# A change to a kernel

A Trainium2 kernel in raw Bass. Each change is traced through the code before it is run; then its result is given, and at the end why.

## The inputs

From the reference program:

~~~python
D_MODEL = 1024
BATCH = 1
SEQ = 256
DEPTH = 2
GRID_W = 64
HEAD_DIM = 64
N_HEADS_TOTAL = D_MODEL // HEAD_DIM
GROUP_HEADS = N_HEADS_TOTAL // 4
GROUP_KV_HEADS = GROUP_HEADS // 2
GQA_GROUP = GROUP_HEADS // GROUP_KV_HEADS
MIX_WIDTH = 4 * GROUP_HEADS * HEAD_DIM
ROPE_THETA = 10000.0
NORM_EPS = 1e-6
Q_BLOCK = 128
NEG_INF = -1e30
NA_WIN_ROWS = 8
NA_WIN_COLS = 16
MLA_Q_RANK = D_MODEL // 4
MLA_KV_RANK = D_MODEL // 8
MLA_NOPE = HEAD_DIM
MLA_ROPE = HEAD_DIM // 2
MLA_V = HEAD_DIM
SW_WINDOW = 128
D_FF = 2816
CONV_W = 3
SPLIT_SIZES = (
    GROUP_HEADS * HEAD_DIM, GROUP_HEADS * HEAD_DIM, GROUP_HEADS * HEAD_DIM,
    MLA_Q_RANK, MLA_KV_RANK, MLA_ROPE,
    GROUP_HEADS * HEAD_DIM, GROUP_KV_HEADS * HEAD_DIM, GROUP_KV_HEADS * HEAD_DIM,
    GROUP_HEADS * HEAD_DIM, GROUP_KV_HEADS * HEAD_DIM, GROUP_KV_HEADS * HEAD_DIM,
)
IN_COLS = sum(SPLIT_SIZES)
HEAD_DIM_2 = D_MODEL // 16
SB_HEADS = 6
ML_HEADS = 6
SG_GROUPS = 4
IN_WIDTH = sum(IN_SIZES)
def setup_inputs(seed=0):
    out = dict(first_inputs(seed))
    for name, value in second_inputs(seed + 1).items():
        if name != "x":
            out[name + "_2"] = value
    return out
def setup_inputs(seed=0):
    import zlib
    import numpy as np
    out = dict(_drawn_inputs(seed))
    spreads = {}
    factors = {'mla_q_gain': 2.866,
     'ax_q_gain': 3.139,
     'ax_k_gain': 3.065,
     'sw_sink': 8.0,
     'conv_b': 4.167,
     'norm1_g_2': 4.338,
     'sb_qn_g_2': 8.0,
     'sb_kn_g_2': 8.0,
     'ml_conv_b_2': 8.0,
     'ml_i_b_2': 64.0,
     'sg_vn_g_2': 8.0,
     'sg_b_2': 8.0,
     'out_g_2': 5.346,
     'norm2_g_2': 8.0}
    for name, (base, spread) in spreads.items():
        noise = np.random.default_rng([zlib.crc32(name.encode()), seed]).standard_normal(out[name].shape)
        drawn = base * np.exp(spread * noise) if base else spread * noise
        out[name] = jnp.asarray(drawn.astype(out[name].dtype))
    for name, factor in factors.items():
        out[name] = (out[name] * factor).astype(out[name].dtype)
    return out
~~~

## The kernel

This version passes the check below. Parts that the changes do not touch are left out, as marked.

~~~python
from collections import namedtuple
from contextlib import ExitStack
import numpy as np
import concourse.bass as bass
from concourse import mybir
F32 = mybir.dt.float32
F32R = mybir.dt.float32r
BF16 = mybir.dt.bfloat16
U32 = mybir.dt.uint32
ALU = mybir.AluOpType
ACT = mybir.ActivationFunctionType
AX = mybir.AxisListType.X
P = 128
T = 256
NT = T // P
D = 1024
KD = D // P
L = 2
# ... lines 19 to 34 left out
PH = 8
TOPK = 16
NKEY = 128
# ... lines 38 to 43 left out
CONST, NCONST = plan_of([("ident", P), ("iota", P), ("tril_t", P), ("suffix", P), ("ones", P)])
# ... lines 45 to 48 left out
def build(nc, a, out, dbg=None, blocks=(1, 2)):
    with ExitStack() as ctx:
        sb = lambda name, shape, dt=F32: ctx.enter_context(nc.sbuf_tensor(name, shape, dt))
        X = sb("X", [P, NT, D])
        CON = sb("CON", [P, NCONST])
        ZERO = sb("ZERO", [P, 512], BF16)
        STAT = sb("STAT", [P, 192])
        HALF = sb("HALF", [P, 64])
        GAINS = sb("GAINS", [P, 5, L, KD])
        ARENA_N = 45824
        HT_AT = ARENA_N
# ... lines 60 to 62 left out
        bank = [ctx.enter_context(nc.psum_tensor(f"bank{i}", [P, 512], F32)) for i in range(8)]
# ... lines 64 to 67 left out
        def S(name):
            if name not in semaphores:
                semaphores[name] = nc.alloc_semaphore(name, row_loaded[-1].num + 1 + len(semaphores))
                numbers_used.add(semaphores[name].num)
            return semaphores[name]
# ... lines 73 to 76 left out
        def view(ap, *dims, off=0):
            return bass.AP(ap.tensor, ap.offset + off, [list(ap.ap[0])] + [list(d) for d in dims])
# ... lines 79 to 85 left out
        ident = const("ident")
# ... lines 87 to 115 left out
        def rope(dve, x1, x2, y1, y2, cos, sin, t1, t2):
            tt = nc.vector.tensor_tensor
            dve.drain()
            tt(t1, x1, cos, ALU.mult)
            tt(t2, x2, sin, ALU.mult)
            dve.drain()
            tt(y1, t1, t2, ALU.subtract)
            dve.drain()
            tt(t1, x2, cos, ALU.mult)
            tt(t2, x1, sin, ALU.mult)
            dve.drain()
            return tt(y2, t1, t2, ALU.add)
# ... lines 128 to 132 left out
        def post_norm(turn, done, out_bank, gain, gain_sem, mg, junk):
# ... lines 134 to 152 left out
            def dve(dve):
# ... lines 154 to 163 left out
                for t in range(NT):
                    dve.wait_ge(S(tag + "_rstd"), before_x + t + 1)
                    nc.vector.scalar_tensor_tensor(X[:, t, :], mg[:, t, :], rstd[:, t:t + 1], X[:, t, :],
# ... lines 167 to 174 left out
        def pre_norm(tag, x_ready, l, which, xn, banks_read=None, first=4, turn=0):
            ss = STAT[:, 120:122]
            before_t, before_k = NT * turn, KD * turn
            def gain(k):
                return GAINS[:, which, l, k:k + 1]
            def act_squares(act):
                for t in range(NT):
                    if x_ready:
                        act.wait_ge(*x_ready(t))
                    nc.scalar.activation(xn[:, t, :], X[:, t, :], ACT.Square, scale=D ** -0.5,
                                         accum_out=ss[:, t:t + 1]).then_inc(S(tag + "_squares"), 1)
            def act_high(act):
                for k in range(KD):
                    act.wait_ge(S(tag + "_turned"), before_k + k + 1)
                    nc.scalar.mul(HT_HI[:, k, :], bank[(k + first) % 8][:, 0:T], gain(k)).then_inc(S(tag + "_hi"), 1)
# ... lines 190 to 196 left out
            def dve_scale(dve):
                for t in range(NT):
                    dve.wait_ge(S(tag + "_rstd"), before_t + t + 1)
                    nc.vector.tensor_scalar(xn[:, t, :], X[:, t, :], ss[:, t:t + 1], None, ALU.mult
# ... lines 201 to 206 left out
            def pe(pe):
                for t in range(NT):
                    pe.wait_ge(S(tag + "_xn"), before_t + t + 1)
                    for k in range(KD):
                        if banks_read and t == 0 and k == 4:
                            banks_read(pe)
                        last = nc.tensor.transpose(bank[(k + first) % 8][:, t * P:(t + 1) * P],
                                                   xn[:, t, k * P:(k + 1) * P], ident)
# ... lines 215 to 218 left out
        def ring_linear(tag, w_view, raw_at, unit_at, chunks, ring):
# ... lines 220 to 235 left out
            def high(act, n):
# ... lines 237 to 241 left out
                nc.scalar.copy(unit(n)[0], raw(n)).then_inc(S(tag + "_hi"), 1)
# ... lines 243 to 262 left out
        def gated_ffn(tag, l, at, x_low):
# ... lines 264 to 342 left out
            def act_split_up(act, s, j, turn):
                act.wait_ge(s_(f"up_loaded{s}"), turn)
                act.wait_ge(s_("up_used"), j)
                for u in range(4):
                    nc.scalar.copy(up_hi[s][u], up_raw[s][:, u, :]).then_inc(s_("up_hi"), 1)
            def act_split_down(act, s, j, turn):
                act.wait_ge(s_(f"down_loaded{s}"), turn)
                act.wait_ge(s_("down_used"), j)
                for n in range(2):
                    nc.scalar.copy(down_hi[s][n], down_raw[s][:, n, :]).then_inc(s_("down_hi"), 1)
# ... lines 353 to 357 left out
            def act(act, fill):
                def take_u(s, j, j0):
                    act.wait_ge(s_("up_used"), j + 2)
                    act.wait_ge(s_("us_free"), j)
                    nc.scalar.copy(us[s], view(bank[4 + s][:, :], (T, 2), (1, T)))
# ... lines 363 to 449 left out
        def first_layers():
# ... lines 451 to 480 left out
            xn = shaped(post_gain_at + 2 * D, NT, D)
# ... lines 482 to 506 left out
            def mixing(l):
# ... lines 508 to 577 left out
                def act(act):
                    junk = shaped(mixed_at + 1600, 256)
                    def taken(c):
                        n0, w = in_chunks[c]
                        act.wait_ge(S(f"in1_{l}_used"), KD * (c + 1))
                        for t in range(NT):
                            last = nc.scalar.copy(z[:, t, n0:n0 + w], in_bank(c, t)[:, 0:w])
# ... lines 585 to 595 left out
                    def lat_scaled():
                        act.wait_ge(s_("lat_rstd"), 1)
                        for t in range(NT):
                            nc.scalar.mul(lat[:, t, 0:256], z[:, t, B_CQ:B_CQ + 256], ssB[:, t:t + 1])
                            nc.scalar.mul(lat[:, t, 256:384], z[:, t, B_CKV:B_CKV + 128], ssB[:, 2 + t:3 + t]
                                          ).then_inc(s_("lat_ready"), 1)
                    def lat_turned():
                        act.wait_ge(s_("lat_params"), 48)
                        for i in range(3):
                            act.wait_ge(s_("lat_turned"), i + 1)
                            nc.scalar.mul(latT[:, i, :], bank[i][:, 0:T], mla_gain[:, i:i + 1]).then_inc(s_("latT_ready"), 1)
                    def lat_up(t):
                        act.wait_ge(s_("lat_up"), 2 * t + 1)
                        nc.scalar.mul(qb[:, t, :], bank[t][:, 0:384], 96 ** -0.5)
                        act.wait_ge(s_("lat_up"), 2 * t + 2)
                        both = lambda off: view(bank[2 + t][:, :], (P, 4), (1, HD), off=off)
                        nc.scalar.copy(view(kvb[:, t, :], (P, 4), (1, HD), off=HD), both(HD))
                        nc.scalar.copy(view(kb[:, t, :], (96, 4), (1, HD)), both(0)).then_inc(s_("up_ready"), 1)
                    def high_parts(g0, g1):
                        for g in range(g0, g1):
                            n = groups[g][1]
                            act.wait_ge(s_("qk_turned"), g + 1)
                            nc.scalar.copy(qk_hi[0:n, g, :], bank[g % 4][0:n, 0:T]).then_inc(s_("qk_hi"), 1)
# ... lines 619 to 630 left out
                    def out_turned(h):
# ... lines 632 to 634 left out
                        nc.scalar.copy(pT[:, h % 2, :, :], view(bank[2 + h % 2][:, :], (T, 2), (1, T))
                                       ).then_inc(s_("att_probsT"), 1)
                    def high_part(pair):
                        act.wait_ge(s_("att_values"), 2 * pair + 2)
                        nc.scalar.copy(HT_HI[:, pair, :], bank[4 + pair % 2][:, 0:T]).then_inc(s_("att_hi"), 1)
# ... lines 640 to 675 left out
                def dve(dve):
                    tt = nc.vector.tensor_tensor
# ... lines 678 to 709 left out
                    def axial_scaled():
# ... lines 711 to 713 left out
                        tt(view(sq, (384, NT), (HD, 6), (1, HD)), view(cqk, (IN1, NT), (HD, 6), (1, HD)),
                           view(ssC, (6, NT), (1, 6), (0, HD)), ALU.mult)
                        dve.drain()
                        tt(c_in, sq, view(ax_gain, (0, NT), (1, 384)), ALU.mult)
# ... lines 718 to 722 left out
                    def low_parts(g0, g1):
                        for g in range(g0, g1):
                            n = groups[g][1]
                            dve.wait_ge(s_("qk_hi"), g + 1)
                            tt(qk_lo[0:n, g, :], bank[g % 4][0:n, 0:T], qk_hi[0:n, g, :], ALU.subtract
# ... lines 728 to 802 left out
                def pe(pe):
                    def lat_turned():
                        pe.wait_ge(s_("lat_ready"), NT)
                        for i in range(3):
                            for t in range(NT):
                                last = nc.tensor.transpose(bank[i][:, t * P:(t + 1) * P], lat[:, t, i * P:(i + 1) * P], ident)
# ... lines 809 to 819 left out
                    def turn_groups(g0, g1):
# ... lines 821 to 829 left out
                        for g in range(g0, g1):
# ... lines 831 to 833 left out
                            for t in range(NT):
                                last = nc.tensor.transpose(bank[g % 4][0:n, t * P:(t + 1) * P], src(t), ident)
# ... lines 836 to 852 left out
                    def turn(h):
# ... lines 854 to 857 left out
                        for t in range(NT):
                            for k in range(2):
                                last = nc.tensor.transpose(bank[2 + h % 2][:, k * T + t * P:k * T + (t + 1) * P],
                                                           p_sb[:, h % 3, t, k * P:(k + 1) * P], ident)
# ... lines 862 to 918 left out
            def feeding(l):
                out, up_down, mixed = out_linear[l], ffn[l], mixings[l]
                out_bank = [[bank[2 * c + t] for c in range(2)] for t in range(NT)]
                after_mix = post_norm(2 * l, out.done, out_bank, mix_post, f"mix_post_{l}", xn, junk)
                mid = pre_norm("norm", after_mix.x_ready, l, 1, xn, after_mix.banks_read, turn=2 * l + 1)
                after_ffn = post_norm(2 * l + 1, up_down.done, up_down.out_bank, ffn_post, f"ffn_post_{l}",
                                      xn, junk)
                if l + 1 < L:
                    following = in_linear[l + 1]
                    pre = pre_norm("norm", after_ffn.x_ready, l + 1, 0, xn, after_ffn.banks_read, turn=2 * l + 2)
# ... lines 929 to 986 left out
            pre = pre_norm("norm", lambda t: (S(f"x_loaded{t}"), 16), 0, 0, xn)
            with nc.Block() as b:
                @b.sync
                def _(sp):
                    for t in range(NT):
                        sp.dma_start(X[:, t, :], a["x"][0, t * P:(t + 1) * P, :]).then_inc(S(f"x_loaded{t}"), 16)
                    sp.dma_start(CON[:, :], a["consts"][:, :]).then_inc(S("consts_loaded"), 16)
                    sp.dma_start(GAINS[:, :, :, :], a["norm_gains"]).then_inc(S("gains_loaded"), 16)
# ... lines 995 to 1038 left out
        def second_layers():
            RING_AT, UNIT_AT = 0, PIECES * PIECE_N
            HEADS_AT, WQ_AT, XN_AT, KEYS_AT, GATES_AT, WORK_AT = 16384, 24576, 32768, 34816, 36864, 38688
# ... lines 1042 to 1058 left out
            xn = shaped(XN_AT, NT, D)
# ... lines 1060 to 1092 left out
            def mixing_in(l, ring):
# ... lines 1094 to 1123 left out
                def high(act, n):
# ... lines 1125 to 1129 left out
                    nc.scalar.copy(unit(n)[0], raw(n)).then_inc(S("in2_hi"), 1)
# ... lines 1131 to 1133 left out
                def act_take(act, c):
                    kind, n0, w, d0 = in_chunks[c]
                    act.wait_ge(S("in2_used"), KD * (c + 1))
                    if c == n_chunks - 1:
                        act.wait_ge(S("vaug_ones"), 1)
                        nc.scalar.copy(d0[:, 0], view(out_bank(c, 0)[:, 0:1], (HD, NH6), (1, HD))
                                       ).then_inc(S("in2_taken_act"), 1)
                    elif kind == "rows":
                        nc.scalar.copy(d0[:, 0, :], out_bank(c, 0)[:, 0:w])
                        nc.scalar.copy(d0[:, 1, :], out_bank(c, 1)[:, 0:w]).then_inc(S("in2_taken_act"), 1)
                    else:
                        if c == 2:
                            act.wait_ge(S("mix2_params"), N_PARAMS)
                        for i in range(2):
                            f = d0 + i
                            nc.scalar.copy(qkc[:, f, :], out_bank(c, i)[:, 0:T])
# ... lines 1150 to 1164 left out
                def sb_high(act, g):
                    act.wait_ge(S("sb_turned"), 6)
                    nc.scalar.copy(sb_hi[:, g, :], bank[4 + g % 3][:, g // 3 * T:(g // 3 + 1) * T]).then_inc(S("sb_high"), 1)
# ... lines 1168 to 1171 left out
                def act(act, attend):
                    for n in range(UNITS, n_units):
# ... lines 1174 to 1208 left out
                        if (c, k) == (9, 3):
                            act.wait_ge(S("ml_silu"), 1)
                            nc.scalar.copy(ml_hi, qkm).then_inc(S("ml_high"), 1)
# ... lines 1212 to 1218 left out
                def dve(dve, attend):
                    tt, stt = nc.vector.tensor_tensor, nc.vector.scalar_tensor_tensor
# ... lines 1221 to 1229 left out
                    for n in range(UNITS, n_units):
                        c, k = n // KD, n % KD
                        low(dve, n)
                        if (c, k) == (2, 0):
                            dve.wait_ge(S("consts2_loaded"), 16)
                            nc.vector.tensor_copy(MASKS[:, 0:P], ident)
# ... lines 1236 to 1244 left out
                        if (c, k) == (4, 5):
                            dve.wait_ge(S("sb_rstd"), 1)
                            tt(sq12, sbqk, view(ss12, (12, NT), (1, 12), (0, HD)), ALU.mult)
                        if (c, k) == (4, 7):
                            dve.drain()
                            tt(sqf, sqf, view(sbg, (0, NT), (1, 768)), ALU.mult).then_inc(S("sb_ready"), 1)
# ... lines 1251 to 1264 left out
                        if (c, k) == (7, 2):
                            dve.drain()
                            tt(row(0), row(0), row(4), ALU.subtract)
# ... lines 1268 to 1270 left out
                        if (c, k) == (7, 3):
                            dve.drain()
                            tt(row(6), row(4), row(5), ALU.add).then_inc(S("m_ready"), 1)
# ... lines 1274 to 1293 left out
                        if (c, k) == (9, 2):
                            dve.wait_ge(S("ml_sigmoid"), 1)
                            tt(qkm, qkm, sgm, ALU.mult).then_inc(S("ml_silu"), 1)
                        if (c, k) == (9, 5):
                            dve.wait_ge(S("ml_high"), 1)
                            tt(ml_lo, qkm, ml_hi, ALU.subtract).then_inc(S("ml_low"), 1)
# ... lines 1300 to 1320 left out
                def pe(pe, attend):
                    def turn_if():
                        pe.wait_ge(S("in2_taken_act"), 4)
                        for side in range(2):
                            for t in range(NT):
                                last = nc.tensor.transpose(bank[7][0:NH6, side * T + t * P:side * T + (t + 1) * P],
                                                           z[:, t, ML_IF + side * NH6:ML_IF + (side + 1) * NH6], ident)
                        last.then_inc(S("if_turned"), 1)
                    def turn_sb():
                        pe.wait_ge(S("sb_ready"), 1)
                        for g in range(6):
                            for t in range(NT):
                                last = nc.tensor.transpose(bank[4 + g % 3][:, (g // 3 * NT + t) * P:(g // 3 * NT + t + 1) * P],
                                                           sqf[:, t, g * P:(g + 1) * P], ident)
                            last.then_inc(S("sb_turned"), 1)
                    def turn_cols():
                        pe.wait_ge(S("em_ready"), 1)
                        id6 = ident[0:NH6, 0:NH6]
# ... lines 1339 to 1394 left out
            q_bank, key_bank = bank[6], bank[7]
# ... lines 1396 to 1400 left out
            out_banks = [(bank[0], bank[1]), (bank[4], bank[5])]
            row_banks = [(bank[0], bank[1]), (bank[2], bank[3])]
            ss16 = [STAT[:, 128 + 16 * t:144 + 16 * t] for t in range(NT)]
            den = [STAT[:, 96 + 6 * t:102 + 6 * t] for t in range(NT)]
            coef, root_junk = STAT[:, 160:166], STAT[:, 166:167]
            xss, x_rstd = STAT[:, 108:112], STAT[:, 112:114]
            HT = [shaped(HT_AT + t * 2 * D, KD, P) for t in range(NT)]
            wq_at = [WQ_AT + h % 4 * 2 * D for h in range(PH)]
            gain_row = arena(WQ_AT + 3 * 2 * D, D)
            keysT = shaped(KEYS_AT, PH, 2, NKEY)
            gate_at, picked_at, dots_at, gelu_at, diag_at = region(GATES_AT, T, T, T, T, 4 * P)
            gate = shaped(gate_at, NT, NPICK)
            picked = shaped(picked_at, NT, NPICK).bitcast(U32)
            dots = shaped(dots_at, NT, NPICK)
            gelu_dots = shaped(gelu_at, NT, NPICK)
            N_DIAG = 4
            diag = [arena(diag_at + i * P, P) for i in range(N_DIAG)]
            def choice(at, eq_at):
                (rest, sv, siu, si, best, rest2, bv, bpu, ku, kf, idx,
                 number) = region(at, 2 * NKEY, 2 * TOPK, 2 * TOPK, 2 * TOPK, T, T, TOPK, TOPK, 2 * TOPK, 2 * TOPK, 2 * TOPK, TOPK)
                pair = lambda at: shaped(at, 2, TOPK)
                return stage(rest=shaped(rest, 2, NKEY), sv=pair(sv), siu=pair(siu).bitcast(U32), si=pair(si),
                             best=arena(best, T), rest2=arena(rest2, T), bv=arena(bv, TOPK), bpu=arena(bpu, TOPK).bitcast(U32),
                             ku=pair(ku).bitcast(U32), kf=pair(kf), idx=pair(idx), number=arena(number, TOPK),
                             eq=shaped(eq_at, 2, TOPK, TOPK))
            choices = [choice(WQ_AT + 7 * D, XN_AT + 3 * 512), choice(WORK_AT, WORK_AT + 1008)]
            Q_AT = WORK_AT + 1792
            q_ring = [shaped(Q_AT + i * 2 * T, 2, NT, P) for i in range(2)]
            sc = [shaped(Q_AT + 4 * T + (h + PH - 1) % PH * 4 * NKEY, 2, NT, NKEY) for h in range(PH)]
            base_at, gate_sum_at = region(EXTRA_AT + NCONST2 + P, 16, len(units))
            base = arena(base_at, 1)
            gate_sum = arena(gate_sum_at, len(units))
            steps = ([(h, (0,)) for h in range(3)] + [(3, (0, 1))] + [(h, (1,)) for h in range(3)]
                     + [(h, (0, 1)) for h in range(4, PH)])
            step_of = {(t, h): i for i, (h, ts) in enumerate(steps) for t in ts}
            step_after_row = {1: 2, 17: 3, 21: 4, 25: 5, 29: 6, 33: 7, 49: 8, 65: 9, 81: 10}
            ADD_ROW, SUM_ROW, NORM_ROW, TURN_ROW, TAKE_ROW = 4, 6, 9, 9, 13
            def mixing_out(l, ring, next_loads):
# ... lines 1439 to 1444 stand in the diff
                    return parts(UNIT_AT + n * 512, 512)
                def w_lo(n):
                    return parts(RING_AT + n * 512, 512)
                def load_out(sp):
                    for q in range(PIECES):
                        sp.wait_ge(S("in2_lo"), 2 * (KD // 2 * len(in_chunks) - PIECES + q) + 2)
                        c, kp = q // (KD // 2), q % (KD // 2)
                        dst = shaped(RING_AT + q * PIECE_N, 2, 512)
                        sp.dma_start(dst, w_view[:, 2 * kp:2 * kp + 2, c * 512:(c + 1) * 512]
                                     ).then_inc(S(f"w_loaded{q}"), 16)
                def blocks(x, j):
                    t, heads = groups[j]
                    return view(x, ((t + 1) * P, len(heads)), (P, t + 1), (1, P))
                def block(x, j, i, kb):
                    t = groups[j][0]
                    at = (i * (t + 1) + kb) * P
                    return x[:, at:at + P]
                def last_blocks(x, j):
                    t, heads = groups[j]
                    return view(x, ((t + 1) * P, len(heads)), (1, P), off=t * P)
                def used(x, j):
                    t, heads = groups[j]
                    return x[:, 0:(t + 1) * len(heads) * P]
                def of_heads(ap, n, step=HD):
                    return view(ap, (step, n), (1, HD))
                mm = nc.tensor.matmul
                def scaled(dve, j):
                    t, heads = groups[j]
                    if j == 0:
                        dve.wait_ge(S("consts2_loaded"), 16)
                    dve.wait_ge(S("sb_scores"), j + 1)
                    if t == 1:
                        first = lambda x: view(x, (2 * P, len(heads)), (1, P))
                        nc.vector.tensor_scalar(first(zs[j]), first(sb_bank[j]), HD ** -0.5, None, ALU.mult)
                    nc.vector.scalar_tensor_tensor(last_blocks(zs[j], j), last_blocks(sb_bank[j], j), HD ** -0.5,
                                                   const("strict_big", (0, len(heads)), (1, P)), ALU.mult, ALU.subtract
                                                   ).then_inc(S("sb_scaled"), 1)
                def softplus(dve, j):
# ... lines 1483 to 1616 left out
                def sp(sp):
# ... lines 1618 to 1624 left out
                    sp.wait_ge(S("x_xn"), NT)
# ... lines 1626 to 1634 left out
                def pool(pool):
                    def x_root(t):
                        pool.wait_ge(S("x_sums"), t + 1)
                        nc.gpsimd.tensor_tensor(x_rstd[:, t:t + 1], xss[:, 2 * t:2 * t + 1], HALF[:, 0:1], ALU.pow
                                                ).then_inc(S("x_rstd"), 1)
# ... lines 1640 to 1657 left out
                            x_root(1)
                def pe(pe):
                    def values(to, n, j, w, v):
                        t, heads = groups[j]
                        for i, h in enumerate(heads):
                            for kb in range(t + 1):
                                last = mm(to[:, h * n:(h + 1) * n], block(w, j, i, kb), v(kb, h), start=(kb == 0),
                                          stop=(kb == t), skip_group_check=True)
                        return last
                    def ml_values(j):
                        if j == 2:
                            pe.wait_ge(S("y_lo"), KD)
                        pe.wait_ge(S("ml_probs"), j + 1)
                        values(ML_OUT, 65, j, mlw[j], lambda kb, h: vaug[:, kb, h, :]).then_inc(S("ml_values"), 1)
                    def sb_values(j):
                        if j == 0:
                            pe.wait_ge(S("in2_taken_act"), 10)
                            pe.wait_ge(S("in2_taken_dve"), 1)
                        if j == 2:
                            pe.wait_ge(S("y_lo"), KD)
                        pe.wait_ge(S("sb_weight"), j + 1)
                        values(SB_OUT, HD, j, lg[j], lambda kb, h: sbv[:, kb, h * HD:(h + 1) * HD]
                               ).then_inc(S("sb_values"), 1)
                    def turn_y(t):
                        pe.wait_ge(S("y_scaled"), t + 1)
                        for k in range(KD):
                            last = nc.tensor.transpose(y_bank[k // 4][:, k % 4 * P:(k % 4 + 1) * P],
                                                       ycat[:, k * P:(k + 1) * P], ident)
                            if k % 4 == 3:
                                last.then_inc(S("y_turned"), 1)
                    def out(t, c):
                        for k in range(KD):
                            n = c * KD + k
                            if n == 0:
                                pe.wait_ge(S("ml_probs"), (2, N_GROUPS)[t])
                            pe.wait_ge(S("y_lo"), t * KD + k + 1)
                            pe.wait_ge(S("w_low"), n + 1)
                            last = mm3(out_banks[t][c][:, :], y_hi[t][:, k, :], y_lo[t][:, k, :], w_hi(n), w_lo(n),
# ... lines 1696 to 1705 stand in the diff
                        h, ts = steps[s]
                        pe.wait_ge(S("ht_act"), ts[-1] + 1)
                        pe.wait_ge(S("ht_dve"), ts[-1] + 1)
                        pe.wait_ge(S(f"wq_loaded{h}"), 16)
                        if s == 0:
                            pe.wait_ge(S("ml_probs"), 4)
                        else:
                            pe.wait_ge(S("q_taken"), s)
                        for side in range(2):
                            w = shaped(wq_at[h] + side * D, KD, P)
                            for k in range(KD):
                                if len(ts) == NT:
                                    to, x = q_bank[:, side * T:(side + 1) * T], view(HT[0][:, k, :], (2 * D, NT), (1, P))
                                    to = view(to, (P, NT), (1, P))
                                else:
                                    at = side * T + ts[0] * P
                                    to, x = q_bank[:, at:at + P], HT[ts[0]][:, k, :]
                                last = mm(to, w[:, k, :], x, start=(k == 0), stop=(k == KD - 1), skip_group_check=True)
                        last.then_inc(S("q_filled"), 1)
                    def key_scores(s):
                        h, ts = steps[s]
                        pe.wait_ge(S("keys_loaded"), 16)
                        pe.wait_ge(S("q_taken"), s + 1)
                        if s >= 1:
                            pe.wait_ge(S("sc_taken"), s)
                        for side in range(2):
                            for t in ts:
                                last = mm(key_bank[:, (2 * side + t) * P:(2 * side + t + 1) * P], q_ring[s % 2][:, side, t, :],
                                          keysT[:, h, side, :], start=True, stop=True, skip_group_check=True)
                        last.then_inc(S("sc_filled"), 1)
                    def add_row(i):
                        t, c = rows[i]
                        pe.wait_ge(S("diagonal_ready"), i + 1)
                        for n in range(2):
                            last = mm(row_banks[t][n][:, :], diag[i % N_DIAG],
                                      slot[i % SLOTS][:, D + n * 512:D + (n + 1) * 512],
                                      start=(c == 0), stop=(c == NPICK - 1), skip_group_check=True)
                        last.then_inc(S("row_used"), 1)
# ... lines 1744 to 1777 left out
                            queries(step_after_row[i])
                        if i - 4 in step_after_row:
                            key_scores(step_after_row[i - 4])
                        if i == TURN_ROW:
                            turn_x(1)
                def act(act):
                    def high(n0, n1):
                        for n in range(n0, n1):
                            q = n // 2
                            if n % 2 == 0:
                                act.wait_ge(S(f"w_loaded{q}"), 16 * (ring[q] + 1))
                            nc.scalar.copy(w_hi(n), w_raw(n)).then_inc(S("w_high"), 1)
                    def y_squares(t):
                        act.wait_ge(S("ml_values"), groups_until[t])
                        if t == 1:
                            act.wait_ge(S("y_turned"), 2)
                        else:
                            act.wait_ge(S("sg_out"), 1)
                        nc.scalar.activation(ycat[:, 768:D], uv[:, t, 0:256], ACT.Square)
                        nc.scalar.activation(of_heads(ycat[:, 384:768], NH6), of_heads(ML_OUT[:, 0:390], NH6, 65), ACT.Square)
                        act.wait_ge(S("sb_values"), groups_until[t])
                        nc.scalar.activation(ycat[:, 0:384], SB_OUT[:, 0:384], ACT.Square).then_inc(S("y_squares"), 1)
                    def y_root(t):
                        act.wait_ge(S("y_sums"), t + 1)
                        nc.scalar.activation(ss16[t], ss16[t], ACT.Sqrt).then_inc(S("y_root"), 1)
                    def root_ahead():
                        nc.scalar.activation(root_junk, HALF[:, 2:3], ACT.Sqrt, scale=-1.0)
                    def y_high(t):
                        for half in range(2):
                            act.wait_ge(S("y_turned"), 2 * t + half + 1)
                            for k in range(4 * half, 4 * half + 4):
                                last = nc.scalar.mul(y_hi[t][:, k, :], y_bank[half][:, k % 4 * P:(k % 4 + 1) * P], gain(k))
                            last.then_inc(S("y_high"), 1)
                    def x_squares(t):
                        for c in range(2):
                            act.wait_ge(S("x_added"), 2 * t + c + 1)
                            cols = slice(c * 512, (c + 1) * 512)
                            nc.scalar.activation(xn[:, t, cols], X[:, t, cols], ACT.Square, scale=D ** -0.5,
# ... lines 1816 to 1823 stand in the diff
                        if s >= 2:
                            act.wait_ge(S("sc_filled"), s - 1)
                        t0, n = ts[0], len(ts)
                        nc.scalar.copy(q_ring[s % 2][:, :, t0:t0 + n, :], view(q_bank[:, t0 * P:t0 * P + 1], (T, 2), (P, n), (1, P))
                                       ).then_inc(S("q_taken"), 1)
# ... lines 1829 to 1837 stand in the diff
                        act.wait_ge(S("gate_arg"), u + 1)
                        nc.scalar.activation(g, g, ACT.Exp, accum_out=gate_sum[:, u:u + 1]).then_inc(S("gate_exp"), 1)
                    def gelu(i):
                        t, c = rows[i]
                        act.wait_ge(S("dots_ready"), i + 1)
                        nc.scalar.activation(gelu_dots[:, t, c:c + 1], dots[:, t, c:c + 1], ACT.Gelu_apprx_tanh
                                             ).then_inc(S("gelu_ready"), 1)
                    root_ahead()
                    high(0, 6)
                    y_squares(0)
                    high(6, 9)
                    y_root(0)
                    high(9, 12)
                    magnitudes(act, 2, 3)
                    logs(act, 2, 3)
                    high(12, 14)
                    y_high(0)
                    high(14, 16)
                    ml_weight(act, 2)
                    ml_weight(act, 3)
                    sb_weight(act, 2)
                    sb_weight(act, 3)
                    x_squares(0)
                    magnitudes(act, 4)
                    logs(act, 4)
                    take_x(0)
                    ml_weight(act, 4)
                    take_queries(0)
                    take_scores(0)
                    sb_weight(act, 4)
                    root_ahead()
                    y_squares(1)
                    y_root(1)
                    take_queries(1)
                    take_scores(1)
                    gate_exp(0)
                    y_high(1)
                    gate_exp(1)
                    for i in range(len(rows)):
# ... lines 1877 to 1879 left out
                        if i == TAKE_ROW:
                            take_x(1)
# ... lines 1882 to 1888 left out
                def dve(dve):
                    v = nc.vector
                    tt, stt = v.tensor_tensor, v.scalar_tensor_tensor
# ... lines 1892 to 1895 left out
                    def low(n0, n1):
                        for n in range(n0, n1):
                            dve.wait_ge(S("w_high"), n + 1)
                            tt(w_lo(n), w_raw(n), w_hi(n), ALU.subtract).then_inc(S("w_low"), 1)
                    def y_sums(t):
# ... lines 1901 to 1906 left out
                        tt(d, d, sums, ALU.max)
# ... lines 1908 to 1910 left out
                        tt(ss[:, 6:12], ss[:, 6:12], d, ALU.mult)
                        dve.drain()
                        tt(ss[:, 6:12], ss[:, 6:12], d, ALU.mult)
                        dve.drain()
                        v.tensor_scalar(ss, ss, 1.0 / HD, EPS, ALU.mult, ALU.add).then_inc(S("y_sums"), 1)
                    def y_scaled(t):
                        each = lambda ap, n: view(ap, (1, n), (0, HD))
                        dve.wait_ge(S("y_root"), t + 1)
                        v.reciprocal(ss16[t], ss16[t])
                        dve.drain()
                        tt(coef, ss16[t][:, 6:12], den[t], ALU.mult)
                        tt(of_heads(ycat[:, 0:384], NH6), of_heads(SB_OUT[:, 0:384], NH6), each(ss16[t][:, 0:6], NH6), ALU.mult)
                        dve.drain()
                        tt(of_heads(ycat[:, 384:768], NH6), of_heads(ML_OUT[:, 0:390], NH6, 65), each(coef, NH6), ALU.mult)
                        tt(of_heads(ycat[:, 768:D], SGG), of_heads(uv[:, t, 0:256], SGG), each(ss16[t][:, 12:16], SGG), ALU.mult)
                        dve.drain()
                        tt(ycat[:, 384:768], ycat[:, 384:768], og[:, t, :], ALU.mult).then_inc(S("y_scaled"), 1)
                    def y_low(t):
                        for k in range(KD):
                            if k % 4 == 0:
                                dve.wait_ge(S("y_high"), 2 * t + k // 4 + 1)
                            stt(y_lo[t][:, k, :], y_bank[k // 4][:, k % 4 * P:(k % 4 + 1) * P], gain(k), y_hi[t][:, k, :],
                                ALU.mult, ALU.subtract).then_inc(S("y_lo"), 1)
                    def add_mixed(t):
                        for c in range(2):
                            dve.wait_ge(S("out2_done"), 2 * t + c + 1)
                            xx = X[:, t, c * 512:(c + 1) * 512]
                            tt(xx, xx, out_banks[t][c][:, :], ALU.add).then_inc(S("x_added"), 1)
                    def x_sum(t):
                        dve.wait_ge(S("x_squares"), 2 * t + 2)
                        v.tensor_scalar(xss[:, 2 * t:2 * t + 1], xss[:, 2 * t:2 * t + 1], xss[:, 2 * t + 1:2 * t + 2], EPS,
                                        ALU.add, ALU.add).then_inc(S("x_sums"), 1)
                    def normed(t):
                        dve.wait_ge(S("x_rstd"), t + 1)
                        if t == 0:
                            dve.wait_ge(S("x_gain_loaded"), 16)
                        stt(xn[:, t, :], X[:, t, :], x_rstd[:, t:t + 1], gain_row, ALU.mult, ALU.mult
# ... lines 1948 to 1955 stand in the diff
                        dve.wait_ge(S("sc_taken"), step_of[t, h] + 1)
                        for side in range(2):
                            v.max(w.sv[:, side, 0:8], sc[h][:, side, t, :])
                        dve.drain()
                        for side in range(2):
                            v.max_index(w.siu[:, side, 0:8], w.sv[:, side, 0:8], sc[h][:, side, t, :])
                            v.match_replace(w.rest[:, side, :], w.sv[:, side, 0:8], sc[h][:, side, t, :], -3e38)
                        dve.drain()
                        for side in range(2):
                            v.max(w.sv[:, side, 8:16], w.rest[:, side, :])
                        dve.drain()
                        for side in range(2):
                            v.max_index(w.siu[:, side, 8:16], w.sv[:, side, 8:16], w.rest[:, side, :])
                        v.tensor_tensor(view(w.best, (16, 16), (1, 16)), view(w.sv[:, 0, 0:1], (1, 16), (0, 16)),
                                        view(w.sv[:, 1, 0:1], (0, 16), (1, 16)), ALU.add)
                        dve.drain()
                    def second_choice(u):
                        t, h = units[u]
                        w = choices[u >= AHEAD]
                        v.max(w.bv[:, 0:8], w.best)
                        v.tensor_copy(view(w.si, (1, 2 * TOPK)), view(w.siu, (1, 2 * TOPK)))
                        dve.drain()
                        v.max_index(w.bpu[:, 0:8], w.bv[:, 0:8], w.best)
                        v.match_replace(w.rest2, w.bv[:, 0:8], w.best, -3e38)
                        dve.drain()
                        v.max(w.bv[:, 8:16], w.rest2)
                        dve.drain()
                        v.max_index(w.bpu[:, 8:16], w.bv[:, 8:16], w.rest2)
                        v.tensor_scalar(gate[:, t, h * TOPK:(h + 1) * TOPK], w.bv, w.bv[:, 0:1], None, ALU.subtract
                                        ).then_inc(S("gate_arg"), 1)
                        dve.drain()
                    def numbers(u):
                        t, h = units[u]
                        w = choices[u >= AHEAD]
                        v.tensor_scalar(w.ku[:, 0, :], w.bpu, 4, None, ALU.logical_shift_right)
                        v.tensor_scalar(w.ku[:, 1, :], w.bpu, 15, None, ALU.bitwise_and)
                        dve.drain()
# ... lines 1993 to 2011 left out
                        v.reciprocal(gate_sum[:, u:u + 1], gate_sum[:, u:u + 1])
                        dve.drain()
                        v.tensor_scalar(g, g, gate_sum[:, u:u + 1], None, ALU.mult)
                        dve.drain()
                    def row_dots(i):
                        t, c = rows[i]
                        u = slot[i % SLOTS][:, 0:D]
                        dve.wait_ge(row_loaded[i % SLOTS], l * loads_a_layer(i) + 16 * (i // SLOTS + 1))
                        v.tensor_tensor_reduce(u, u, xn[:, t, :], 1.0, 0.0, ALU.mult, ALU.add, dots[:, t, c:c + 1]
                                               ).then_inc(S("dots_ready"), 1)
                    def diagonal(i):
                        t, c = rows[i]
                        if i % TOPK == 0:
                            normalise(i // TOPK)
                        dve.wait_ge(S("gelu_ready"), i + 1)
                        if i >= N_DIAG:
                            dve.wait_ge(S("row_used"), i - N_DIAG + 1)
                        v.tensor_scalar(diag[i % N_DIAG], ident, gelu_dots[:, t, c:c + 1], gate[:, t, c:c + 1],
                                        ALU.mult, ALU.mult).then_inc(S("diagonal_ready"), 1)
                    def add_out(t):
                        dve.wait_ge(S("row_used"), (t + 1) * NPICK)
                        for n in range(2):
                            xx = X[:, t, n * 512:(n + 1) * 512]
                            v.tensor_tensor(xx, xx, row_banks[t][n][:, :], ALU.add)
                    ml_probs(0)
                    ml_probs(1)
                    low(0, 5)
                    y_sums(0)
                    scaled(dve, 2)
                    scaled(dve, 3)
                    low(5, 8)
                    y_scaled(0)
                    softplus(dve, 2)
                    softplus(dve, 3)
                    y_low(0)
                    low(8, 16)
                    sb_arg(dve, 2)
                    sb_arg(dve, 3)
# ... lines 2050 to 2061 stand in the diff
                    numbers(0)
                    y_sums(1)
                    y_scaled(1)
                    y_low(1)
                    first_choice(1)
                    second_choice(1)
                    numbers(1)
                    for i in range(len(rows)):
                        row_dots(i)
                        if i >= 1:
                            diagonal(i - 1)
                        if i == ADD_ROW:
                            add_mixed(1)
                        if i == SUM_ROW:
                            x_sum(1)
                        if i == NORM_ROW:
                            normed(1)
                        if i == TAKE_ROW:
                            take_x(1)
                        u = i // TOPK + AHEAD
                        if i % TOPK == 11 and u < len(units):
                            first_choice(u)
                        if i % TOPK == 15 and u < len(units):
                            second_choice(u)
                        if i % TOPK == 3 and AHEAD <= u - 1 < len(units):
                            numbers(u - 1)
                        if i == NPICK + 4:
                            add_out(0)
                    diagonal(len(rows) - 1)
                    add_out(NT - 1)
                return stage(load_out=load_out, sp=sp, pool=pool, pe=pe, act=act, dve=dve, scaled=scaled, softplus=softplus,
                             sb_arg=sb_arg, magnitudes=magnitudes, logs=logs, sb_weight=sb_weight, sb_scores=sb_scores,
                             suffix_sums=suffix_sums, ml_rows=ml_rows, ml_scores=ml_scores, gates=gates, gated=gated,
                             ml_weight=ml_weight)
            ring = [0] * PIECES
            for l in range(L):
                first = mixing_in(l, ring)
                ring = [ring[q] + len(range(q, first.pieces, PIECES)) for q in range(PIECES)]
# ... lines 2100 to 2102 left out
                pre = pre_norm("pre2", None, l, 2, xn, first=0)
# ... lines 2104 to 2149 left out
        with nc.Block() as b:
            @b.sync
            def _(sp):
                sp.dma_start(out[0].rearrange("(t p) d -> p t d", p=P), X[:, :, :]).then_inc(S("stored"), 16)
                sp.wait_ge(S("stored"), 16)
def constants():
# ... lines 2156 to 2164 left out
    put("ident", np.eye(P))
# ... lines 2166 to 2171 left out
    before = p[:, None] < p
# ... lines 2173 to 2188 left out
def lay_out(i):
# ... lines 2190 to 2229 left out
    r["layer_base"] = np.broadcast_to(np.arange(L, dtype=np.float32).reshape(L, 1, 1) * (NKEY * NKEY), (L, P, 1)).copy()
# ... lines 2231 to 2244 left out
~~~

## The check

Each version is built for the chip and then run in the instruction-level simulator with its race detector on. The run must end, and the outputs must be finite and agree with the reference within bounds. A version can fail by a data race, a semaphore race, a deadlock, NaN or inf, wrong values, a read of memory that it has not written, or a refusal by the build. The simulator fills memory that was never written with NaN and refuses most reads of bytes that still belong to an earlier tile. The race detector takes semaphore waits and drains, with what follows from them, as order. Queue order serves between TensorE's matmuls and transposes, except in the row-tile case below; on another engine it does not order a compute instruction's write after an earlier compute instruction's read, whatever the distance. It also counts as data races, when nothing orders them, two engines on one PSUM bank and 32-partition quadrant, reads included; two matmuls from different row tiles of one tiling mode into one bank and quadrant; and two Pool instructions in which different Q7 cores both read or both write the same 16 partitions, the cores being counted from each operand's start partition. A wait on an engine's compute instruction covers its earlier compute instructions. Most reads of SBUF or PSUM bytes last written under another tensor's name are refused, padding included.

## Change 1, to the kernel above

~~~diff
--- before.py
+++ after.py
@@ -1439,6 +1439,8 @@
                 w_view = a["w_out_2"][l].rearrange("(k p) n -> p k n", p=P)
                 def gain(k):
                     return GAINS[:, 4, l, k:k + 1]
+                def x_gain(k):
+                    return GAINS[:, 3, l, k:k + 1]
                 def w_raw(n):
                     return arena(RING_AT + n * 512, 512)
                 def w_hi(n):
@@ -1696,10 +1698,10 @@
                                        k == 0, k == KD - 1)
                         last.then_inc(S("out2_done"), 1)
                     def turn_x(t):
-                        pe.wait_ge(S("x_xn"), t + 1)
+                        pe.wait_ge(S("x_added"), 2 * t + 2)
                         for k in range(KD):
                             last = nc.tensor.transpose(out_banks[t][k // 4][:, k % 4 * P:(k % 4 + 1) * P],
-                                                       xn[:, t, k * P:(k + 1) * P], ident)
+                                                       X[:, t, k * P:(k + 1) * P], ident)
                             if k % 4 == 3:
                                 last.then_inc(S("x_turned"), 1)
                     def queries(s):
@@ -1816,8 +1818,9 @@
                                                  accum_out=xss[:, 2 * t + c:2 * t + c + 1]).then_inc(S("x_squares"), 1)
                     def take_x(t):
                         act.wait_ge(S("x_turned"), 2 * t + 1)
-                        nc.scalar.copy(HT[t][:, 0:4, :], view(out_banks[t][0][:, :], (P, 4), (1, P))
-                                       ).then_inc(S("ht_act"), 1)
+                        for k in range(3):
+                            last = nc.scalar.mul(HT[t][:, k, :], out_banks[t][0][:, k * P:(k + 1) * P], x_gain(k))
+                        last.then_inc(S("ht_act"), 1)
                     def take_queries(s):
                         ts = steps[s][1]
                         act.wait_ge(S("q_filled"), s + 1)
@@ -1829,9 +1832,11 @@
                     def take_scores(s):
                         h, ts = steps[s]
                         act.wait_ge(S("sc_filled"), s + 1)
-                        t0, n = ts[0], len(ts)
-                        nc.scalar.copy(sc[h][:, :, t0:t0 + n, :], view(key_bank[:, t0 * P:t0 * P + 1], (T, 2), (P, n), (1, P))
-                                       ).then_inc(S("sc_taken"), 1)
+                        act.wait_ge(S("x_rstd"), ts[-1] + 1)
+                        for t in ts:
+                            last = nc.scalar.mul(sc[h][:, :, t, :], view(key_bank[:, t * P:t * P + 1], (T, 2), (1, P)),
+                                                 x_rstd[:, t:t + 1])
+                        last.then_inc(S("sc_taken"), 1)
                     def gate_exp(u):
                         t, h = units[u]
                         g = gate[:, t, h * TOPK:(h + 1) * TOPK]
@@ -1948,8 +1953,9 @@
                             ).then_inc(S("x_xn"), 1)
                     def take_x(t):
                         dve.wait_ge(S("x_turned"), 2 * t + 2)
-                        v.tensor_copy(HT[t][:, 4:8, :], view(out_banks[t][1][:, :], (P, 4), (1, P))
-                                      ).then_inc(S("ht_dve"), 1)
+                        v.tensor_scalar(HT[t][:, 3, :], out_banks[t][0][:, 3 * P:4 * P], x_gain(3), None, ALU.mult)
+                        tt(HT[t][:, 4:8, :], view(out_banks[t][1][:, :], (P, 4), (1, P)),
+                           view(x_gain(4), (1, 4), (0, P)), ALU.mult).then_inc(S("ht_dve"), 1)
                     def first_choice(u):
                         t, h = units[u]
                         w = choices[u >= AHEAD]
@@ -2050,12 +2056,12 @@
                     add_mixed(0)
                     scaled(dve, 4)
                     x_sum(0)
-                    normed(0)
+                    take_x(0)
                     ml_probs(2)
                     ml_probs(3)
-                    take_x(0)
                     softplus(dve, 4)
                     sb_arg(dve, 4)
+                    normed(0)
                     first_choice(0)
                     ml_probs(4)
                     second_choice(0)
~~~

### Trace

1. The diff, in order.
 - `x_gain(k)` is new: a [P,1] column of `GAINS[:, 3, l, k]`.
 - `turn_x(t)` on TensorE waits `x_added` at 2t+2 instead of `x_xn`, and transposes `X` instead of `xn` into `out_banks[t]`.
 - `take_x(t)` on ScalarE takes k=0..2 of `out_banks[t][0]`, scaled by gain, and signals `ht_act` once.
 - `take_scores(s)` adds a wait on `x_rstd` and scales each `key_bank` slice into `sc[h]`.
 - `take_x(t)` on VectorE takes k=3 from `out_banks[t][0]` and k=4..7 from `out_banks[t][1]`, then signals `ht_dve`.
 - The VectorE sequence moves `take_x(0)` ahead of `ml_probs(2)` and `normed(0)` behind `sb_arg(dve, 4)`.

2. `x_gain`: `GAINS` is `[P, 5, L, KD]`, so index 3 is in range for l=0,1 and k=0..7. `gains_loaded` belongs to the first layers' Block. Which vector sits at index 3 is decided in `lay_out`, left out. `view(x_gain(4), (1, 4), (0, P))` reads columns 4..7, each broadcast over 128, which matches a 4 by 128 output. The bound holds; the contents stay unseen.

3. `turn_x`: does TensorE read finished `X` and overwrite drained banks? `add_mixed(t)` waits `out2_done`, reads `out_banks[t][c]`, writes the half row of `X`, and increments `x_added` once for each c. For t=0 the wait is 2, for t=1 it is 4; both cover both halves of `X` and both bank reads. The next printed writer of `X[:, 0]` is `add_out(0)`, after `row_used` reaches `NPICK`; row 0's matmuls are issued after the transposes of `turn_x(0)`. Shapes are 128 by 128 fp32. This closes on `x_added`.

4. Arithmetic: is the norm still applied? The old path turned `X * rstd * gain`. Now HT holds `X.T * gain`, the partition after the transpose being the feature, so `x_gain(k)` is the right per-partition scalar. The query and key products are linear, and `key_bank` has tokens on partitions, because `q_ring[..., t, :]` is the stationary operand. Multiplying by `x_rstd[:, t]` there restores the factor. `row_dots` still reads `xn`, produced by `normed`. The algebra agrees.

5. `take_scores` waits: step 0 is `(0, (0,))` and waits `x_rstd` at 1; `x_root(0)` needs `x_sums` 1, from `x_sum(0)`, now ahead of `take_x(0)`. Step 3 is `(3, (0, 1))` and waits 2; `x_sum(1)` comes at row 6, and `step_after_row` puts this step's queries after row 17. The last step, (7, (0, 1)), also waits 2. No cycle in the printed lines. The pair of muls writes disjoint t slices, and the increment on the last covers the earlier one.

6. Operands on ScalarE and VectorE: PSUM to SBUF fp32 with a [P,1] SBUF scalar is legal on both. `tt` has one PSUM input and one SBUF input, within the Trainium skill's PSUM page limit of one PSUM tensor input for a VectorE instruction.

7. Now the split of bank `out_banks[t][0]`. Which engines touch it in `take_x`? ScalarE: `nc.scalar.mul(HT[t][:, k, :], out_banks[t][0][:, k * P:(k + 1) * P], x_gain(k))` for k=0,1,2, columns 0..383. VectorE: `v.tensor_scalar(HT[t][:, 3, :], out_banks[t][0][:, 3 * P:4 * P], ...)`, columns 384..511. For t=0 both are bank 0, for t=1 both are bank 4, on all 128 partitions. Before the change ScalarE read only bank 0 or 4 and VectorE only bank 1 or 5. The columns are disjoint, but the Trainium skill's PSUM page states that ScalarE-read with VectorE-read on one bank and quadrant collides even at disjoint columns, and the check counts it.

8. Does a semaphore order the two reads? ScalarE waits `x_turned` at 2t+1: 1 for t=0, 3 for t=1. VectorE waits 2t+2: 2 and 4. Both values come from TensorE transposes, so they order each reader after the writes, not against the other reader. `ht_act` is waited by `queries` on TensorE; VectorE's `take_x` has no wait on it, and ScalarE's has none on `ht_dve`.

9. Could neighbouring waits give an order at t=0? On ScalarE the sequence is `x_squares(0)`, `magnitudes(act, 4)`, `logs(act, 4)`, `take_x(0)`. On VectorE it is `scaled(dve, 4)`, `x_sum(0)`, `take_x(0)`. `x_sum(0)` waits `x_squares`, which precedes ScalarE's `take_x(0)`, so it does not cover it. Any waits inside `magnitudes` and `logs` are left out; they could place ScalarE after VectorE only if they met something VectorE signals after `take_x(0)`. This instance is therefore probable, not proved.

10. At t=1, bank 4: VectorE's row 13 runs `row_dots(13)`, `diagonal(12)`, `take_x(1)`. `diagonal(12)` waits `gelu_ready` at 13, which is gelu 12, and `row_used` at 9. ScalarE's `take_x(1)` stands in its iteration 13, after gelu 12, so VectorE's wait does not cover it. In the other direction, gelu 13 waits `dots_ready` at 14, set by `row_dots(13)`, ahead of VectorE's `take_x(1)`. Dots 15 comes after VectorE's `take_x(1)`, but ScalarE needs it only at gelu 14, after its own iteration 13. The gap at lines 1877-1879 may place the gelu call, but the printed waits leave bank 4 read by both engines with nothing between. `x_turned` 3 and 4 come from back-to-back groups of transposes, so the reads can genuinely overlap.

11. ScalarE starting at `x_turned` 1 while TensorE still transposes k=4..7 is harmless: those go to `out_banks[t][1]`. TensorE reuse of bank 0 in `add_row(0)` is behind `queries`, which waits both `ht_act` and `ht_dve`.

12. The moved order: VectorE's `take_x(0)` now precedes `ml_probs(2)`. Would TensorE need `ml_probs` 3 before `turn_x(0)`? `out(0, c)` needs 2, and `queries(0)` needs 4 but follows `turn_x(0)`. Where `ml_values(2)`, needing 3, stands is in lines 1744-1777, left out; a hang is only possible. `normed(0)` still precedes `row_dots(0)`, and its `xn[:, 0]` ends at XN_AT+1024, below the `eq` region at XN_AT+1536.

13. Forecast by rank: the unordered ScalarE and VectorE reads of one PSUM bank in `take_x`, clear at t=1 and likely at t=0, break the bank rule whatever the values are. A hang through the unseen TensorE order comes second. The rescaling itself should give correct numbers. A data race is expected.

Verdict before the run: it fails with a data race (chance of passing: 4 in 100).

### Result

The version failed with a data race.

~~~text
PsumBankConflict: PSUM bank conflict (core 0): DVE READ(bank0) and the earlier Activation READ(bank0) both use PSUM bank 0, partitions 0-31, and nothing orders them: the earlier instruction is Activation instruction #1018 and engine DVE is only synchronized with Activation instructions through #1012.
Prior Instruction I-8143 : ACT Activation out=[dt.float32@ARENA_set+46080:[[49920, 128], [1, 128]]] in=[dt.float32@bank0_set+256:[[512, 128], [1, 128]], 0, dt.float32@GAINS_set+50:[[80, 128], [1, 1]], 0] func=ActivationFunctionType.Identity  update:S[ht_act]++1
Current Instruction I-8904 : DVE TensorScalarPtr wait:S[x_turned]>=2 out=[dt.float32@ARENA_set+46208:[[49920, 128], [1, 128]]] in=[dt.float32@bank0_set+384:[[512, 128], [1, 128]], dt.float32@GAINS_set+51:[[80, 128], [1, 1]]] op0=AluOpType.mult reverse0=False op1=AluOpType.bypass reverse1=False apply_transpose=False is_tensor_scalar_addr=False is_scalar_tensor_tensor=False is_tensor_tensor_scan=False negate_second_output=False 
~~~

## Trying a fix

Step 7 found this fault. Activation #1018, I-8143, writes ARENA offset 46080, which is k=2 of HT[0], from bank0 columns 256 to 383. DVE's I-8904 reads columns 384 to 511, guarded only by `x_turned` 2. One engine must own each first bank.

~~~diff
--- before.py
+++ after.py
@@ -1819,5 +1819,5 @@
                     def take_x(t):
                         act.wait_ge(S("x_turned"), 2 * t + 1)
-                        for k in range(3):
+                        for k in range(4):
                             last = nc.scalar.mul(HT[t][:, k, :], out_banks[t][0][:, k * P:(k + 1) * P], x_gain(k))
                         last.then_inc(S("ht_act"), 1)
@@ -1954,5 +1954,4 @@
                     def take_x(t):
                         dve.wait_ge(S("x_turned"), 2 * t + 2)
-                        v.tensor_scalar(HT[t][:, 3, :], out_banks[t][0][:, 3 * P:4 * P], x_gain(3), None, ALU.mult)
                         tt(HT[t][:, 4:8, :], view(out_banks[t][1][:, :], (P, 4), (1, P)),
                            view(x_gain(4), (1, 4), (0, P)), ALU.mult).then_inc(S("ht_dve"), 1)
~~~

ScalarE now reads all of `out_banks[t][0]` and VectorE only `out_banks[t][1]`, for both values of t, so the conflict goes at banks 0 and 4 without a new wait. `ht_act` and `ht_dve` keep one increment per t and still cover all eight k. The remaining risk is a fault hidden behind the first: the early `take_x(0)` against left-out lines, or the contents of `GAINS` index 3. Neither looks likely. Chance of passing: 83 in 100.

The patched version passed the check.

The run confirms that with one reader for each bank in `take_x` the check passes, at bank 0 and at bank 4 alike; the patched version was not run on a chip. The patch cures the fault and adds no wait. It gives up the change's share of column block 3 for VectorE. "One engine must own each first bank" is too strong: a semaphore wait between the two reads would order them too.

## Why change 1 failed

The rule that decides the case is the check's: two engines on one bank and 32-partition quadrant need an order between them, reads included, whatever the columns. Before the change `take_x` kept to it by giving ScalarE all of `out_banks[t][0]` and VectorE all of `out_banks[t][1]`, so no order between the two reads was needed.

On a chip, by the Trainium skill's PSUM page, two readers overlapping on one bank and quadrant raise `PSUM_COLLISION` and mostly get wrong data, disjoint columns included. Harm needs the reads to overlap in time; this kernel on a chip is not run.

The trace in hindsight. The forecast was right. Step 7 decided it by giving the bank, both readers and the rule; step 8 showed that `x_turned` orders neither reader against the other.

Step 9 left the t=0 instance "probable, not proved", because the bodies of `magnitudes` and `logs` are left out; the message settles it. Step 10's bank 4 instance rests partly on left-out lines and no message names it, so it stays likely.

The pass of the patched version, which keeps the new order and scaling, settles for the simulator the doubts on the contents of `GAINS[:, 3, l, k]` (step 2) and on the possible hang (step 12), and bears out the algebra of step 4.

To carry over. When a change lets two engines use one PSUM bank, list the reads and writes of each bank and 32-partition quadrant by engine: disjoint columns do not separate them, and a shared wait on the TensorE writer orders neither against the other.
